# A change to a kernel

A Trainium2 kernel in Tile for eight cores. Each change is traced through the code before it is run; then its result is given, and at the end why.

## The inputs

From the reference program:

~~~python
D_MODEL = 1024
BATCH = 1
SEQ = 1024
DEPTH = 1
PLE_DIM = 256
D_MIX = D_MODEL
GDN_HEADS = 4
GDN_DK = 128
GDN_DV = 128
GDN_QK_W = GDN_HEADS * GDN_DK
GDN_V_W = GDN_HEADS * GDN_DV
GDN_CONV = 4
GDN_CHUNK = 64
CONF_CH = D_MIX - GDN_V_W
CONF_WIDTH = 31
N_GROUPS = 8
EXPERTS_PER_GROUP = 8
N_EXPERTS = N_GROUPS * EXPERTS_PER_GROUP
TOP_K = 2
D_EXPERT = 256
MOE_BLOCK = 128
EPS = 1e-6
IN_COLS = 2 * GDN_QK_W + 2 * GDN_V_W + 2 * GDN_HEADS + 2 * CONF_CH
kernel_name = 'hybrid_gdn_conformer_hmoe_block'
_drawn_inputs = setup_float32
def setup_float32(seed: int = 0) -> dict:
    key = jax.random.key(0)
    ks = jax.random.split(key, 24)
    f32 = jnp.float32
    def nrm(k, shape, scale):
        return jax.random.normal(k, shape, f32) * scale
    def gain(k, shape):
        return 1.0 + 0.05 * jax.random.normal(k, shape, f32)
    dt = jnp.exp(jax.random.uniform(ks[5], (DEPTH, GDN_HEADS), f32, np.log(1e-3), np.log(1e-1)))
    return {
        'x': nrm(ks[0], (BATCH, SEQ, D_MODEL), 1.0),
        'p': nrm(ks[1], (DEPTH, BATCH, SEQ, PLE_DIM), 1.0),
        'g_mix': gain(ks[2], (DEPTH, D_MODEL)),
        'w_in': nrm(ks[3], (DEPTH, D_MODEL, IN_COLS), D_MODEL ** -0.5),
        'w_conv_qkv': nrm(ks[4], (DEPTH, GDN_CONV, 2 * GDN_QK_W + GDN_V_W), GDN_CONV ** -0.5),
        'a_log': jnp.log(jax.random.uniform(ks[6], (DEPTH, GDN_HEADS), f32, 1.0, 16.0)),
        'dt_bias': dt + jnp.log(-jnp.expm1(-dt)),
        'g_gdn_out': gain(ks[7], (DEPTH, GDN_DV)),
        'b_glu': nrm(ks[8], (DEPTH, 2 * CONF_CH), 0.02),
        'w_conv_dw': nrm(ks[9], (DEPTH, CONF_WIDTH, CONF_CH), CONF_WIDTH ** -0.5),
        'b_conv_dw': nrm(ks[10], (DEPTH, CONF_CH), 0.02),
        'ln_conv_g': gain(ks[11], (DEPTH, CONF_CH)),
        'ln_conv_b': nrm(ks[12], (DEPTH, CONF_CH), 0.02),
        'w_out': nrm(ks[13], (DEPTH, D_MIX, D_MODEL), D_MIX ** -0.5),
        'g_moe': gain(ks[14], (DEPTH, D_MODEL)),
        'w_group_router': nrm(ks[15], (DEPTH, D_MODEL, N_GROUPS), D_MODEL ** -0.5),
        'w_expert_router': nrm(ks[16], (DEPTH, D_MODEL, N_EXPERTS), D_MODEL ** -0.5),
        'w_up': nrm(ks[17], (DEPTH, N_EXPERTS, D_MODEL, 2 * D_EXPERT), D_MODEL ** -0.5),
        'w_down': nrm(ks[18], (DEPTH, N_EXPERTS, D_EXPERT, D_MODEL), D_EXPERT ** -0.5),
        'g_ple': gain(ks[19], (DEPTH, D_MODEL)),
        'w_ple_gate': nrm(ks[20], (DEPTH, D_MODEL, D_MODEL), D_MODEL ** -0.5),
        'w_ple_proj': nrm(ks[21], (DEPTH, PLE_DIM, D_MODEL), PLE_DIM ** -0.5),
        'g_final': gain(ks[22], (D_MODEL,)),
    }
def setup_float32(seed=0):
    import zlib
    import numpy as np
    out = dict(_drawn_inputs(seed))
    spreads = {}
    factors = {'b_glu': 3.714, 'ln_conv_b': 4.496, 'g_ple': 6.908}
    for name, (base, spread) in spreads.items():
        noise = np.random.default_rng([zlib.crc32(name.encode()), seed]).standard_normal(out[name].shape)
        drawn = base * np.exp(spread * noise) if base else spread * noise
        out[name] = __import__('jax').numpy.asarray(drawn.astype(out[name].dtype))
    for name, factor in factors.items():
        out[name] = (out[name] * factor).astype(out[name].dtype)
    return out
def setup_inputs():
    return {k: jnp.asarray(v).astype(jnp.bfloat16) for k, v in setup_float32(0).items()}
~~~

## The kernel

This version passes the check below. Parts that the changes do not touch are left out, as marked.

~~~python
import math
import concourse.bass as bass
from concourse import mybir
from concourse.masks import make_identity
from concourse.libnrt import PhysicalAddress, get_dma_mask_from_physical, logical_to_physical_core_id
A = mybir.AluOpType
F = mybir.ActivationFunctionType
X = mybir.AxisListType
f32 = mybir.dt.float32
bf = mybir.dt.bfloat16
u32 = mybir.dt.uint32
ALL = [list(range(8))]
EPS = 1e-6
# ... lines 14 to 20 left out
def kernel(tc, ins, outs):
    nc = tc.nc
    out = outs[0]
    V, S, G, T = nc.vector, nc.scalar, nc.gpsimd, nc.tensor
# ... lines 25 to 30 left out
    vhd = V.snap(vpid // 2)
# ... lines 32 to 34 left out
    with P0c as P0, PSc as PS:
        def ps(tag="ps"):
            return PS.tile([128, 512], f32, name=tag, tag=tag, bufs=5 if tag == "ps" else 3)
        def psb(tag="ps"):
            return PS.tile([128, 1024], bf, name=tag + "b", tag=tag, bufs=5 if tag == "ps" else 3)
        def a2a(o, i, pat="R P S F -> S P R F", rep=False):
            with tc.collective(replica_groups=ALL, shared_outs=[o], sems=1) as cc:
                (recv,) = cc.sems
                if rep:
                    inc = cc.remote_dma_broadcast_einops(o, i, remote_sem=recv, repeat=pat)
                else:
                    inc = cc.remote_dma_broadcast_einops(o, i, remote_sem=recv, rearrange=pat)
                cc.wait_inc(recv, inc, acquire=[o])
# ... lines 48 to 52 left out
        xo = t("xo", [128, 1024])
        po = t("po", [128, 256])
        mixc = t("mixc", [128, 8, 64])
        mixg = t("mixg", [128, 8, 64])
        ident = t("ident", [128, 128])
        vT = t("vT", [128, 24], f32)
        gmoe, gple = vT[:, 0:8], vT[:, 8:16]
        epsc = t("epsc", [128, 1], f32)
# ... lines 61 to 65 left out
        mhalf = t("mhalf", [128, 8], f32)
# ... lines 67 to 72 left out
        q1 = lambda n, s, d=bf: P1.tile(s, d, name=n)
        f2 = lambda n: P1.tile([128, 512], f32, name=n, tag="f2", bufs=4)
        PEc = tc.sbuf_pool(name="pe", bufs=1, side="right")
        PE_ = PEc.__enter__()
        qe = lambda n, s, d=bf: PE_.tile(s, d, name=n)
        wo = q1("wo", [128, 8, 1024])
        xm = PE_.tile([128, 4, 1024], bf, name="xm", tag="xmdw")
        xh = qe("xh", [32, 1024])
        wi = qe("wi", [128, 6, 8, 128])
        wba = qe("wba", [128, 8, 8])
# ... lines 83 to 86 left out
        al4 = q1("al4", [128, 4])
# ... lines 88 to 95 left out
        S.dma_start(out=vA[0:8, :], in_=ins["g_mix"][0].rearrange("(k p) -> k p", p=128))
        for i in range(4):
            nc.sync.dma_start(out=xm[:, i, :], in_=x[bass.ds(j * 512 + 128 * i, 128), :])
        S.dma_start(out=wba[:], in_=wik[:, :, 2048:2056])
        S.dma_start(out=al4[:], in_=ins["a_log"][:, :].broadcast_to([128, 4]))
        S.dma_start(out=dt4[:], in_=ins["dt_bias"][:, :].broadcast_to([128, 4]))
        nc.sync.dma_start(out=xh[:], in_=x[bass.ds(j * 480, 32), :])
        ldw(0)
        nc.sync.dma_start(
# ... lines 105 to 111 stand in the diff
        for a in range(2):
            nc.sync.dma_start(out=vB[26 + a : 27 + a, :], in_=ins["b_glu"][:, bass.ds(hd * 128 + 512 * a, 128)])
# ... lines 114 to 135 left out
        sel4 = q1("sel4", [128, 64])
# ... lines 137 to 143 left out
        onef = q1("onef", [128, 128], f32)
# ... lines 145 to 148 left out
        jcol = q1("jcol", [128, 1], f32)
        V.tensor_copy(jcol[:], two[:, bass.ds(vj, 1)])
        ss = q1("ss", [128, 8], f32)
        V.memset(ss[:], 1024.0)
        gA = qe("gA", [128, 20], f32)
        pv = psb("pf")
        T.transpose(pv[:, 0:8], vA[0:8, :], ident[0:8, 0:8])
        V.tensor_copy(gA[:, 0:8], pv[:, 0:8])
        n1 = qe("n1", [128, 8, 544])
        jk_ = lambda: P1.tile([128, 1024], bf, name="junk", tag="f2", bufs=4)
        def tr_x(src, P, c0, w):
            pt = psb()
            for k in range(8):
                T.transpose(pt[:, k * 128 : k * 128 + w], src[:, k * 128 : k * 128 + 128], ident[0:P, 0:P])
            V.tensor_tensor(
                n1[:, :, c0 : c0 + w],
                pt[:].rearrange("p (k t) -> p k t", k=8)[:, :, 0:w],
                gA[:, 0:8].unsqueeze(2).broadcast_to([128, 8, w]),
# ... lines 167 to 198 stand in the diff
        sel(t3, [[64, 2], [1, 64]], A.is_ge, 0, -1)
        sel(t3, [[-64, 2], [0, 64]], A.is_ge, 0, 1)
# ... lines 201 to 219 left out
        for li in range(6):
# ... lines 221 to 226 left out
        oc = q1("oc", [128, 128])
# ... lines 228 to 236 left out
        kT, qT = kq[:, 0, :], kq[:, 1, :]
        vt = q1("vt", [128, 512])
        dq = qe("dq", [128, 12, 128])
        ba = q1("ba", [128, 4, 8], f32)
        sc = q1("sc", [128, 64], f32)
        bet, y, ay, g = sc[:, 0:4], sc[:, 4:8], sc[:, 8:12], sc[:, 12:16]
        eg = sc[:, 24:40]
        sk, br2, sq, ngc = sc[:, 40:44], sc[:, 44:48], sc[:, 48:52], sc[:, 52:56]
# ... lines 245 to 247 left out
        Dm = q1("Dm", [128, 512], f32)
        Dm3 = Dm[:].rearrange("p (i c) -> p i c", i=4)
        LT = q1("LT", [128, 4, 128])
        qkT = q1("qkT", [128, 4, 128])
        Tm = q1("Tm", [128, 4, 128])
        Um = q1("Um", [128, 4, 128])
        Mb = q1("Mb", [128, 6, 4, 128])
        nP = q1("nP", [128, 4, 128])
        vk = q1("vk", [128, 4, 256])
        kd = q1("kd", [128, 2, 4, 128])
        dg = q1("dg", [128, 8, 128])
        vB2 = qe("vB2", [128, 4], f32)
        vCT = qe("vCT", [128, 32], f32)
        bcv, ggo, bu, bgh = vB2[:, 0:1], vB2[:, 1:2], vB2[:, 2:3], vB2[:, 3:4]
# ... lines 262 to 264 left out
        fz = lambda n: P1.tile([128, 512], f32, name=n, tag="fz", bufs=3)
# ... lines 266 to 279 left out
        cT = q1("cT", [128, 8, 64])
        uw = q1("uw", [128, 4, 256])
# ... lines 282 to 285 left out
        Qd = q1("Qd", [128, 512])
        Qe = q1("Qe", [128, 512])
        Yt = q1("Yt", [128, 512])
        zs = q1("zs", [128, 512])
# ... lines 290 to 296 left out
        V.memset(e128[:], 16.0 * 128.0 * EPS)
        exc = tc.collective(replica_groups=ALL, shared_outs=[Sall[:], mixc[:], mixg[:]], sems=3)
# ... lines 299 to 314 stand in the diff
                    if k == 0:
                        tile[0] = ps("pf" if b else "ps")
                    T.matmul(tile[0][:, 0:272], lhsT=wi[:, b, k, :], rhs=n1[:, k, c], start=(k == 0), stop=(k == 7))
                return [(1, lambda k=k: one(k)) for k in range(8)]
            def rawev(b, hf, tile):
                c = slice(272 * hf, 272 * hf + 272)
                return lambda: V.tensor_tensor(raw[:, b, c], tile[0][:, 0:272], R[:, c], A.mult)
            pcs = {}
            def conv4m(b, i):
                if i == 0:
                    pcs[b] = ps("pf" if b else "ps")
                db = [1, 0, 2][b]
                T.matmul(pcs[b][:], lhsT=dq[:, 3 * i + db, :], rhs=raw[:, b, 29 + i : 29 + i + 512], start=(i == 0), stop=(i == 3))
            ths = {}
            def conv4t(b):
                ths[b] = f2("th")
                S.activation(ths[b][:], pcs[b][:], F.Tanh, scale=0.5)
# ... lines 332 to 417 stand in the diff
            conv4t(0)
            V.tensor_scalar(bet, bet, 0.5, 0.5, A.mult, A.add)
            pD = ps()
            for i in range(4):
# ... lines 422 to 436 stand in the diff
            for i in range(4):
                T.matmul(pG[:, 128 * i : 128 * i + 128], lhsT=kT[:, 128 * i : 128 * i + 128], rhs=kT[:, 128 * i : 128 * i + 128], start=True, stop=True)
            ptk = psb("pf")
            for i in range(4):
                T.transpose(ptk[:, 128 * i : 128 * i + 128], kT[:, 128 * i : 128 * i + 128], ident[:])
# ... lines 442 to 450 stand in the diff
            V.tensor_scalar(sk, pk[:, 0:4], 4 * EPS, None, A.add)
# ... lines 452 to 458 stand in the diff
                    V.scalar_tensor_tensor(LT[:, i, :], pG[:, 128 * i : 128 * i + 128], br2[:, i : i + 1], Dm3[:, i, :], A.mult, A.mult)
                lmb = lambda li: lm[:, li, :].unsqueeze(1).broadcast_to([128, 2, 128])
# ... lines 461 to 518 stand in the diff
                    V.tensor_copy(vT[:], pvb[:, 0:24])
                    V.tensor_copy(vB2[:], pvb[:, 24:28])
# ... lines 521 to 548 stand in the diff
                    T.matmul(pU[:, 0:256], lhsT=Um[:, i, :], rhs=vk[:, i, :], start=True, stop=True)
                    if i % 2:
                        S.activation(uw[:, i, :], pU[:, 0:256], F.Copy, scale=br2[:, i : i + 1])
# ... lines 552 to 558 stand in the diff
                        i = 2 * gp + m
                        T.matmul(pA[:, 128 * m : 128 * m + 128], lhsT=uw[:, i, 128:256], rhs=kd[:, h, i, :], start=False, stop=(m == 1), skip_group_check=True)
                    dst = AT[:, h, 2 * gp : 2 * gp + 2, :].rearrange("p i c -> p (i c)")
                    if h:
# ... lines 563 to 573 stand in the diff
                pks[n] = ps()
                T.matmul(pks[n][:, 0:128], lhsT=kd[:, h, i, :], rhs=uw[:, i, 0:128], start=True, stop=(n == 0))
            def xfm(n):
                i, h = n // 2, n % 2
                pX1 = ps()
# ... lines 579 to 596 stand in the diff
                T.matmul(pks[n][:, 0:128], lhsT=AT[:, h, i, :], rhs=Xp[:, n, :], start=False, stop=True)
                S.activation(Xp[:, n + 1, :], pks[n][:, 0:128], F.Copy)
# ... lines 599 to 695 stand in the diff
        PW = PWc.__enter__()
        wd[0] = PW.tile([128, 8, 2, 1024], bf, name="wd")
        G.tensor_copy(wd[0][0:1, 0:4, 0, 0:1], mixg[0:1, 0:4, 0:1])
# ... lines 699 to 713 stand in the diff
            st = q2_("st", [128, 24], f32)
# ... lines 715 to 741 left out
            def build_O(q):
                src = ps_[:].rearrange("p (c i) -> p c i", c=8)[:, :, 2 * q : 2 * q + 2]
# ... lines 744 to 762 left out
            ptp = psb("pf")
# ... lines 764 to 769 left out
            pz2 = [ps("pf"), ps("pf")]
# ... lines 771 to 797 left out
            with tc.collective(replica_groups=ALL, shared_outs=[r[:] for r in Xr], sems=4) as cc:
                incs = []
                for q in range(4):
# ... lines 801 to 814 left out
                    incs.append(cc.remote_dma_broadcast_einops(Xr[q][:].rearrange("p r k f -> p r (k f)"), Xs[:].rearrange("p r k f -> p r (k f)"), remote_sem=cc.sems[q], rearrange="R P S F -> S P R F"))
                for q in range(4):
                    cc.wait_inc(cc.sems[q], incs[q], acquire=[Xr[q][:]])
# ... lines 818 to 824 left out
            pc2 = [ps("pf"), ps("pf")]
# ... lines 826 to 922 left out
                pct = ps("pf")
# ... lines 924 to 953 left out
            pwm2 = ps("pf")
# ... lines 955 to 983 left out
            pwm3 = ps("pf")
# ... lines 985 to 1004 left out
            of = P2.tile([128, 1024], bf, name="of", tag="xrof")
            oa = [P2.tile([128, 8, 256], bf, name="oa%d" % n, tag="xs", bufs=4) for n in range(4)]
            with tc.collective(replica_groups=ALL, shared_outs=[o[:] for o in oa], sems=4) as cc:
# ... lines 1008 to 1010 left out
                for arm in tc.SwitchCoreId([mybir.EngineType.Pool]):
# ... lines 1012 to 1015 left out
                    for n in range(4):
                        cc.remote_dma(
                            oa[n][:, rank, :], of[:, 256 * n : 256 * n + 256],
                            remote_sem=cc.sems[n], pid=d0.pnc, routing_id=d0.rid, dma_engine_mask=masks[rank],
                        )
                    if rank == 0:
                        for n in range(4):
                            cc.wait_inc(cc.sems[n], sum(m.bit_count() for m in masks), acquire=[oa[n][:]])
# ... lines 1024 to 1030 left out
~~~

## The check

Each version is built for the chip and then run in the instruction-level simulator with its race detector on. The run must end, and the outputs must be finite and agree with the reference within bounds. A version can fail by a data race, a semaphore race, a deadlock, NaN or inf, wrong values, a read of memory that it has not written, or a refusal by the build. The simulator fills memory that was never written with NaN and refuses most reads of bytes that still belong to an earlier tile. Tile gives a tile its slot at its first write; tiles of one tag take their slots in the order in which the code first writes them, while other ready work may be reordered; a deadlock over slots is found when the kernel is built.

## Change 1, to the kernel above

~~~diff
--- before.py
+++ after.py
@@ -105,7 +105,7 @@
             out=vA[8:20, :],
             in_=ins["w_conv_qkv"][0].rearrange("i (b c) -> (i b) c", b=3)[:, bass.ds(hd * 128, 128)],
         )
-        for b in range(1, 6):
+        for b in (2, 4, 3, 1, 5):
             ldw(b)
         nc.sync.dma_start(out=vB[24:25, :], in_=ins["b_conv_dw"][:, :])
         nc.sync.dma_start(out=vB[25:26, :], in_=ins["g_gdn_out"][:, :])
@@ -167,32 +167,16 @@
                 A.mult,
             )
         for i in range(4):
+            if i == 3:
+                tr_x(xh[:], 32, 0, 32)
             tr_x(xm[:, i, :], 128, 32 + 128 * i, 128)
             S.activation(jk_()[:, :], xm[:, i, :], F.Square, accum_out=ss[:, i : i + 1])
-        tr_x(xh[:], 32, 0, 32)
         S.activation(jk_()[0:32, :], xh[:], F.Square, accum_out=ss[0:32, 4:5])
-        pba = ps("pf")
-        for i in range(4):
-            for k in range(8):
-                T.matmul(pba[:, 8 * i : 8 * i + 8], lhsT=n1[:, k, 32 + 128 * i : 160 + 128 * i], rhs=wba[:, k, :], start=(k == 0), stop=(k == 7))
         rs = q1("rs", [128, 8], f32)
-        S.activation(rs[:], ss[:], F.Ln, bias=epsc[:], scale=1.0 / 1024)
-        S.activation(rs[:], rs[:], F.Exp, scale=-0.5)
-        V.tensor_tensor(rs[:, 4:5], rs[:, 4:5], jcol[:], A.mult)
         dR_ = f2("dR")
         dR = dR_[:].rearrange("p (i c) -> p i c", i=4)
         dRh = qe("dRh", [32, 32], f32)
-        for i in range(4):
-            V.tensor_scalar(dR[:, i, :], ident[:], rs[:, i : i + 1], None, A.mult)
-        V.tensor_scalar(dRh[:], ident[0:32, 0:32], rs[0:32, 4:5], None, A.mult)
         R = qe("R", [128, 544], f32)
-        pR = ps("pf")
-        for i in range(4):
-            T.matmul(pR[:, 128 * i : 128 * i + 128], lhsT=onef[:], rhs=dR[:, i, :], start=True, stop=True)
-        pRh = ps("pf")
-        T.matmul(pRh[:, 0:32], lhsT=onef[0:32, :], rhs=dRh[:], start=True, stop=True)
-        S.activation(R[:, 32:544], pR[:], F.Copy)
-        S.activation(R[:, 0:32], pRh[:, 0:32], F.Copy)
         tri = q1("tri", [128, 128])
         G.memset(tri[:], 1.0)
         t3 = tri[:].rearrange("p (b c) -> p b c", b=2)
@@ -299,16 +283,35 @@
         cc = exc.__enter__()
         with tc.manual_schedule(engines={mybir.EngineType.PE, mybir.EngineType.DVE, mybir.EngineType.Activation}):
             class Fill:
-                def __init__(self, items):
-                    self.items, self.pos = items, 0
+                def __init__(self):
+                    self.items, self.pos, self.q, self.done = [], 0, [], set()
                 def take(self, n):
                     while self.pos < len(self.items):
-                        kind, fn = self.items[self.pos]
-                        if kind and n <= 0:
+                        w, fn = self.items[self.pos]
+                        if w and n <= 0:
                             return
-                        n -= kind
+                        n -= w
+                        self.pos += 1
                         fn()
-                        self.pos += 1
+                def slot(self, n=1):
+                    for _ in range(n):
+                        if self.q:
+                            name, fn = self.q.pop(0)
+                            fn()
+                            self.done.add(name)
+                def need(self, name):
+                    while name not in self.done:
+                        if self.q:
+                            self.slot()
+                        else:
+                            assert self.pos < len(self.items), name
+                            self.take(1)
+                def group(self, mms, parts, after=()):
+                    for x in after:
+                        self.items.append((0, lambda x=x: self.need(x)))
+                    self.items += mms
+                    self.items.append((0, lambda: self.q.extend(parts)))
+            FL = Fill()
             def mm8(b, hf, tile):
                 c = slice(272 * hf, 272 * hf + 272)
                 def one(k):
@@ -332,86 +335,130 @@
             def conv4v(b):
                 dst = vt[:] if b == 2 else kq[:, b, :]
                 V.scalar_tensor_tensor(dst, ths[b][:], 1.0, pcs[b][:], A.add, A.mult)
-            pvq = psb("pf")
+            pba = ps("pf")
+            pwx = ps()
+            def baproj(i):
+                for k in range(8):
+                    T.matmul(pba[:, 8 * i : 8 * i + 8], lhsT=n1[:, k, 32 + 128 * i : 160 + 128 * i], rhs=wba[:, k, :], start=(k == 0), stop=(k == 7))
+            def warm(n, w=512):
+                for _ in range(n):
+                    T.matmul(pwx[:, 0:w], lhsT=ident[:], rhs=xm[:, 0, 0:w], start=True, stop=True)
+            warm(2)
+            baproj(0)
+            warm(2)
+            baproj(1)
+            warm(3)
+            pvq = psb()
             T.transpose(pvq[:, 0:20], vA[0:20, :], ident[0:20, 0:20])
-            V.tensor_tensor(ba[:], pba[:, 0:32].rearrange("p (i c) -> p i c", c=8), rs[:, 0:4].unsqueeze(2).broadcast_to([128, 4, 8]), A.mult)
+            baproj(2)
+            warm(1)
             V.tensor_copy(gA[:, 8:20], pvq[:, 8:20])
-            for db in (1, 0, 2):
+            for db in (1, 2, 0):
                 G.tensor_tensor(
                     dq[:].rearrange("p (i b) c -> p b i c", b=3)[:, db],
                     ident[:].unsqueeze(1).broadcast_to([128, 4, 128]),
                     gA[:, 8:20].rearrange("p (i b) -> p b i", b=3)[:, db].unsqueeze(2).broadcast_to([128, 4, 128]),
                     A.mult,
                 )
+            tk = [[None], [None]]
+            for kind, fn in mm8(0, 0, tk[0]):
+                fn()
+            baproj(3)
             S.activation(al4[:], al4[:], F.Exp)
+            S.activation(rs[:], ss[:], F.Ln, bias=epsc[:], scale=1.0 / 1024)
+            S.activation(rs[:], rs[:], F.Exp, scale=-0.5)
+            for i in range(2):
+                S.activation(dR[:, i, :], ident[:], F.Copy, scale=rs[:, i : i + 1])
             V.tensor_copy(sc[:, 20:21], dt4[:, bass.ds(vhd, 1)])
+            V.tensor_copy(sc[:, 21:22], al4[:, bass.ds(vhd, 1)])
+            V.tensor_tensor(rs[:, 4:5], rs[:, 4:5], jcol[:], A.mult)
+            for i in (2, 3):
+                V.tensor_scalar(dR[:, i, :], ident[:], rs[:, i : i + 1], None, A.mult)
+            V.tensor_scalar(dRh[:], ident[0:32, 0:32], rs[0:32, 4:5], None, A.mult)
+            pR, pRh = ps("pf"), ps("pf")
+            for i in range(4):
+                T.matmul(pR[:, 128 * i : 128 * i + 128], lhsT=onef[:], rhs=dR[:, i, :], start=True, stop=True)
+            T.matmul(pRh[:, 0:32], lhsT=onef[0:32, :], rhs=dRh[:], start=True, stop=True)
+            V.tensor_tensor(ba[:], pba[:, 0:32].rearrange("p (i c) -> p i c", c=8), rs[:, 0:4].unsqueeze(2).broadcast_to([128, 4, 8]), A.mult)
             V.tensor_scalar(y.unsqueeze(2), ba[:, :, bass.ds(vhd + 4, 1)], sc[:, 20:21], None, A.add)
             V.scalar_tensor_tensor(ay, y, -1.0, y, A.mult, A.max)
             S.activation(ay, ay, F.Exp, scale=-1.0)
             S.activation(ay, ay, F.Ln, bias=1.0)
+            S.activation(R[:, 32:544], pR[:], F.Copy)
+            S.activation(R[:, 0:32], pRh[:, 0:32], F.Copy)
+            S.preload_act_table_set("exp_and_others")
             V.tensor_copy(bet.unsqueeze(2), ba[:, :, bass.ds(vhd, 1)])
-            V.tensor_copy(sc[:, 21:22], al4[:, bass.ds(vhd, 1)])
-            tk = [[None], [None]]
             for kind, fn in mm8(0, 1, tk[1]):
                 fn()
             V.scalar_tensor_tensor(g, y, 0.0, ay, A.max, A.add)
             V.tensor_scalar(g, g, sc[:, 21:22], -1.0, A.mult, A.mult)
-            rawev(0, 1, tk[1])()
-            for kind, fn in mm8(0, 0, tk[0]):
-                fn()
-            S.activation(bet, bet, F.Tanh, scale=0.5)
             V.tensor_copy(gb[:, 0], g)
             V.tensor_tensor(gl[:], g, gb[:, 0], A.subtract)
             V.tensor_copy(gb[:, 1], gl[:])
             rawev(0, 0, tk[0])()
+            rawev(0, 1, tk[1])()
+            S.activation(bet, bet, F.Tanh, scale=0.5)
             for i in range(4):
                 V.tensor_scalar(gt[:, 0, i, :], tri[:], g[:, i : i + 1], None, A.mult)
                 V.tensor_scalar(gt[:, 1, i, :], tri[:], gl[:, i : i + 1], None, A.mult)
-            tv, tq_, tz_ = [[None], [None]], [[None], [None]], [None]
-            tgt, tut = [[None], [None]], [[None], [None]]
             pg = ps()
             for a in range(2):
                 for x_, mk in enumerate((tri[:], sbd[:], hsel[:, 0, :], hsel[:, 1, :])):
                     T.matmul(pg[:, 4 * x_ : 4 * x_ + 4], lhsT=mk, rhs=gb[:, a], start=(a == 0 and x_ == 0), stop=(a == 1 and x_ == 3), skip_group_check=True)
             S.activation(eg, pg[:, 0:16], F.Exp)
+            tiles = {n: [None] for n in ("v1", "v0", "g1", "g0", "u1", "u0", "q1", "q0", "z")}
+            tg, tu, zt = {}, {}, {}
             def z_one(k):
                 if k == 0:
-                    tz_[0] = ps("pf")
-                T.matmul(tz_[0][:], lhsT=wi[:, 5, k, :], rhs=n1[:, k, 32:544], start=(k == 0), stop=(k == 7))
-            tg = {}
-            def zev():
-                zr = fz("zr")
-                V.tensor_tensor(zr[:], tz_[0][:], R[:, 32:544], A.mult)
-                tz = fz("tz")
-                S.activation(tz[:], zr[:], F.Tanh, scale=0.5)
-                V.scalar_tensor_tensor(zs[:], tz[:], 1.0, zr[:], A.add, A.mult)
-            def gev(hf):
+                    tiles["z"][0] = ps("pf")
+                T.matmul(tiles["z"][0][:], lhsT=wi[:, 5, k, :], rhs=n1[:, k, 32:544], start=(k == 0), stop=(k == 7))
+            def z_a():
+                zt["r"] = fz("zr")
+                V.tensor_tensor(zt["r"][:], tiles["z"][0][:], R[:, 32:544], A.mult)
+            def z_b():
+                zt["t"] = fz("tz")
+                S.activation(zt["t"][:], zt["r"][:], F.Tanh, scale=0.5)
+            def z_c():
+                V.scalar_tensor_tensor(zs[:], zt["t"][:], 1.0, zt["r"][:], A.add, A.mult)
+            def g_a(hf):
+                tg[hf] = fz("tg")
+                V.tensor_tensor(tg[hf][:, 0:272], tiles["g%d" % hf][0][:, 0:272], R[:, 272 * hf : 272 * hf + 272], A.mult)
+            def g_b(hf):
+                S.activation(tg[hf][:, 0:272], tg[hf][:, 0:272], F.Tanh, scale=0.5, bias=bgh)
+            def u_a(hf):
+                tu[hf] = fz("tu")
+                V.tensor_tensor(tu[hf][:, 0:272], tiles["u%d" % hf][0][:, 0:272], R[:, 272 * hf : 272 * hf + 272], A.mult)
+                G.tensor_scalar(tu[hf][:, 0:272], tu[hf][:, 0:272], bu, None, A.add)
+            def u_b(hf):
                 c = slice(272 * hf, 272 * hf + 272)
-                tg[hf] = fz("tg")
-                V.tensor_tensor(tg[hf][:, 0:272], tgt[hf][0][:, 0:272], R[:, c], A.mult)
-                S.activation(tg[hf][:, 0:272], tg[hf][:, 0:272], F.Tanh, scale=0.5, bias=bgh)
-            def uev(hf):
-                c = slice(272 * hf, 272 * hf + 272)
-                tu = fz("tu")
-                V.tensor_tensor(tu[:, 0:272], tut[hf][0][:, 0:272], R[:, c], A.mult)
-                S.activation(tu[:, 0:272], tu[:, 0:272], F.Identity, bias=bu)
-                V.scalar_tensor_tensor(u[:, c], tg[hf][:, 0:272], 1.0, tu[:, 0:272], A.add, A.mult)
-            grp = [
-                (mm8(2, 1, tv[1]), rawev(2, 1, tv[1])),
-                (mm8(2, 0, tv[0]), rawev(2, 0, tv[0])),
-                (mm8(1, 1, tq_[1]), rawev(1, 1, tq_[1])),
-                (mm8(1, 0, tq_[0]), rawev(1, 0, tq_[0])),
-                ([(1, lambda k=k: z_one(k)) for k in range(8)], zev),
-                (mm8(4, 1, tgt[1]), lambda: gev(1)),
-                (mm8(3, 1, tut[1]), lambda: uev(1)),
-                (mm8(4, 0, tgt[0]), lambda: gev(0)),
-                (mm8(3, 0, tut[0]), None),
-            ]
-            items, ev = [], None
-            for mms, fn in grp:
-                items += mms[:2] + ([(0, ev)] if ev else []) + mms[2:]
-                ev = fn
-            FL = Fill(items)
+                V.scalar_tensor_tensor(u[:, c], tg[hf][:, 0:272], 1.0, tu[hf][:, 0:272], A.add, A.mult)
+                if hf == 0:
+                    V.tensor_scalar(u[:, 0:32], u[:, 0:32], jcol[:], None, A.mult)
+            def u_c(b):
+                V.tensor_copy(u2[0:64, b, 2:544], u[64 * b : 64 * b + 64, 2:544])
+                V.tensor_copy(u2[64:128, b, 2:543], u[64 * b : 64 * b + 64, 3:544])
+            pcv = [None]
+            def tap(g_):
+                if g_ == 0:
+                    pcv[0] = ps("pf")
+                for b in range(2):
+                    T.matmul(pcv[0][64 * b : 64 * b + 64, :], lhsT=dw2[:, b, g_, :], rhs=u2[:, b, 2 + 2 * g_ : 514 + 2 * g_], start=(g_ == 0), stop=(g_ == 15), tile_position=(0, 64 * b))
+            FL.group(mm8(2, 1, tiles["v1"]), [("v1", rawev(2, 1, tiles["v1"]))])
+            FL.group(mm8(2, 0, tiles["v0"]), [("v0", rawev(2, 0, tiles["v0"]))])
+            FL.group(mm8(4, 1, tiles["g1"]), [("g1", lambda: g_a(1))], ["v1"])
+            FL.group([(2, lambda i=i: conv4m(2, i)) for i in range(4)], [("c2", lambda: conv4t(2)), ("vt", lambda: conv4v(2))], ["v0"])
+            FL.group(mm8(3, 1, tiles["u1"]), [("u1", lambda: u_a(1))], ["g1"])
+            FL.group(mm8(4, 0, tiles["g0"]), [("g0", lambda: g_a(0))], ["vt"])
+            FL.group(mm8(3, 0, tiles["u0"]), [("u0", lambda: u_a(0))], ["u1"])
+            FL.group(
+                mm8(1, 1, tiles["q1"]),
+                [("q1", rawev(1, 1, tiles["q1"])), ("gb1", lambda: g_b(1)), ("ub1", lambda: u_b(1)), ("gb0", lambda: g_b(0)), ("ub0", lambda: u_b(0))],
+                ["g0"],
+            )
+            FL.group(mm8(1, 0, tiles["q0"]), [("q0", rawev(1, 0, tiles["q0"])), ("uc0", lambda: u_c(0)), ("u2", lambda: u_c(1))], ["u0"])
+            FL.group([(2, lambda k=k: z_one(k)) for k in range(8)], [("z", z_a), ("zb", z_b), ("zs", z_c)], ["q1"])
+            FL.group([(2, lambda i=i: conv4m(1, i)) for i in range(4)], [("c1", lambda: conv4t(1)), ("qT", lambda: conv4v(1))], ["q0"])
+            FL.group([(2, lambda g_=g_: tap(g_)) for g_ in range(16)], [], ["z", "qT", "u2"])
             FL.take(2)
             for i in range(4):
                 conv4m(0, i)
@@ -422,15 +469,11 @@
                 T.matmul(pD[:, 128 * i : 128 * i + 128], lhsT=kst[:], rhs=gt[:, 0, i, :], start=True, stop=False)
                 T.matmul(pD[:, 128 * i : 128 * i + 128], lhsT=kst[:], rhs=gt[:, 1, i, :], start=False, stop=False)
                 T.matmul(pD[:, 128 * i : 128 * i + 128], lhsT=ident[:], rhs=neg[:], start=False, stop=True)
-            FL.take(3)
+            FL.take(4)
             conv4v(0)
             S.activation(Dm[:], pD[:], F.Exp)
-            def vkk(i):
-                S.activation(vk[:, i, 128:256], k4[:, i, :], F.Copy, scale=ngc[:, i : i + 1])
             def vkv(i):
                 S.activation(vk[:, i, 0:128], ptv[:, 128 * i : 128 * i + 128], F.Copy, scale=sq[:, i : i + 1])
-            def kd1(i):
-                S.activation(kd[64:128, 1, i, :], k4[64:128, i, :], F.Copy, scale=eg[64:128, 4 + i : 5 + i])
             k2 = P1.tile([128, 512], bf, name="k2", tag="kq2")
             V.tensor_tensor(k2[:], kT, kT, A.mult)
             pG = ps()
@@ -442,9 +485,9 @@
             k4 = ptk[:, 0:512].rearrange("p (i c) -> p i c", i=4)
             V.tensor_scalar(ngc, eg[:, 0:4], -1.0, None, A.mult)
             for i in range(4):
-                vkk(i)
-            kd1(0)
-            kd1(1)
+                S.activation(vk[:, i, 128:256], k4[:, i, :], F.Copy, scale=ngc[:, i : i + 1])
+            for i in range(4):
+                S.activation(kd[64:128, 1, i, :], k4[64:128, i, :], F.Copy, scale=eg[64:128, 4 + i : 5 + i])
             pk = ps()
             for i in range(4):
                 T.matmul(pk[:, i : i + 1], lhsT=k2[:, 128 * i : 128 * i + 128], rhs=ones[:, 0:1], start=True, stop=True)
@@ -452,7 +495,6 @@
             V.reciprocal(br2, sk)
             V.tensor_tensor(br2, br2, bet, A.mult)
             G.tensor_tensor(sq, sk, phalf[:, 0:4], A.pow)
-            pt0 = [None, None]
             for gp in range(2):
                 r = slice(2 * gp, 2 * gp + 2)
                 for i in (2 * gp, 2 * gp + 1):
@@ -461,58 +503,65 @@
                 V.tensor_tensor(Mb[:, 0, r], LT[:, r], lmb(0), A.mult)
                 V.tensor_tensor(Um[:, r], ident[:].unsqueeze(1).broadcast_to([128, 2, 128]), Mb[:, 0, r], A.subtract)
                 V.tensor_tensor(Mb[:, 1, r], LT[:, r], lmb(1), A.mult)
-                FL.take(5 if gp else 9)
-                pt0[gp] = psb()
-                for i in (2 * gp, 2 * gp + 1):
-                    T.transpose(pt0[gp][:, 128 * (i % 2) : 128 * (i % 2) + 128], Um[:, i, :], ident[:])
-                S.activation(Tm[:, r].rearrange("p i c -> p (i c)"), pt0[gp][:, 0:256], F.Copy)
-                kd1(2 + gp)
+            V.tensor_tensor(kd[0:64, 0], k4[0:64], eg[0:64, 4:8].unsqueeze(2).broadcast_to([64, 4, 128]), A.mult)
             for li in range(2, 6):
                 G.tensor_tensor(Mb[:, li], LT[:], lm[:, li, :].unsqueeze(1).broadcast_to([128, 4, 128]), A.mult)
             G.tensor_tensor(dg[:], ident[:].unsqueeze(1).broadcast_to([128, 8, 128]), eg[:, 8:16].unsqueeze(2).broadcast_to([128, 8, 128]), A.mult)
             dE = P1.tile([128, 4, 128], bf, name="dE", tag="kq2")
             G.tensor_tensor(dE[:], ident[:].unsqueeze(1).broadcast_to([128, 4, 128]), eg[:, 0:4].unsqueeze(2).broadcast_to([128, 4, 128]), A.mult)
-            V.tensor_tensor(kd[0:64, 0], k4[0:64], eg[0:64, 4:8].unsqueeze(2).broadcast_to([64, 4, 128]), A.mult)
-            FA = [0, 0, 1, 1, 1, 2]
-            FB = [0, 0, 1, 3, 3, 4]
-            for li in range(1, 6):
-                pPs, pTs, pXs = {}, {}, {}
-                for gp in range(2):
-                    r = slice(2 * gp, 2 * gp + 2)
-                    pPs[gp] = ps()
+            dwu = PE_.tile([128, 4096], bf, name="dwu", tag="xmdw")
+            dw2 = dwu[:, 0:2048].rearrange("p (b g c) -> p b g c", b=2, g=16)
+            u2 = dwu[:, 2048:3136].rearrange("p (b t) -> p b t", b=2)
+            def Um0T(gp):
+                r = slice(2 * gp, 2 * gp + 2)
+                pt0 = psb()
+                for i in (2 * gp, 2 * gp + 1):
+                    T.transpose(pt0[:, 128 * (i % 2) : 128 * (i % 2) + 128], Um[:, i, :], ident[:])
+                S.activation(Tm[:, r].rearrange("p i c -> p (i c)"), pt0[:, 0:256], F.Copy)
+            pTs = {}
+            def lvP(li, gp):
+                r = slice(2 * gp, 2 * gp + 2)
+                pP = ps()
+                for ii in range(2):
+                    i = 2 * gp + ii
+                    T.matmul(pP[:, 128 * ii : 128 * ii + 128], lhsT=Mb[:, li, i, :], rhs=Tm[:, i, :], start=True, stop=True)
+                S.activation(nP[:, r, :].rearrange("p i c -> p (i c)"), pP[:, 0:256], F.Copy, scale=-1.0)
+                if li < 5:
+                    pTs[gp] = ps()
+                    for ii in range(2):
+                        T.matmul(pTs[gp][:, 128 * ii : 128 * ii + 128], lhsT=ident[:], rhs=Tm[:, 2 * gp + ii, :], start=(ii == 0), stop=False, skip_group_check=True)
+            def lvT(li, gp):
+                r = slice(2 * gp, 2 * gp + 2)
+                if li < 5:
                     for ii in range(2):
                         i = 2 * gp + ii
-                        T.matmul(pPs[gp][:, 128 * ii : 128 * ii + 128], lhsT=Mb[:, li, i, :], rhs=Tm[:, i, :], start=True, stop=True)
-                    S.activation(nP[:, r, :].rearrange("p i c -> p (i c)"), pPs[gp][:, 0:256], F.Copy, scale=-1.0)
-                FL.take(FA[li])
+                        T.matmul(pTs[gp][:, 128 * ii : 128 * ii + 128], lhsT=Um[:, i, :], rhs=nP[:, i, :], start=False, stop=(ii == 1), skip_group_check=True)
+                pX = ps()
+                for ii in range(2):
+                    i = 2 * gp + ii
+                    T.matmul(pX[:, 128 * ii : 128 * ii + 128], lhsT=nP[:, i, :], rhs=Um[:, i, :], start=True, stop=True)
                 if li < 5:
-                    for gp in range(2):
-                        pTs[gp] = ps()
-                        for ii in range(2):
-                            T.matmul(pTs[gp][:, 128 * ii : 128 * ii + 128], lhsT=ident[:], rhs=Tm[:, 2 * gp + ii, :], start=(ii == 0), stop=False, skip_group_check=True)
-                for gp in range(2):
-                    r = slice(2 * gp, 2 * gp + 2)
-                    if li < 5:
-                        for ii in range(2):
-                            i = 2 * gp + ii
-                            T.matmul(pTs[gp][:, 128 * ii : 128 * ii + 128], lhsT=Um[:, i, :], rhs=nP[:, i, :], start=False, stop=(ii == 1), skip_group_check=True)
-                    pXs[gp] = ps()
-                    for ii in range(2):
-                        i = 2 * gp + ii
-                        T.matmul(pXs[gp][:, 128 * ii : 128 * ii + 128], lhsT=nP[:, i, :], rhs=Um[:, i, :], start=True, stop=True)
-                    if li < 5:
-                        S.activation(Tm[:, r, :].rearrange("p i c -> p (i c)"), pTs[gp][:, 0:256], F.Copy)
-                    V.tensor_tensor(Um[:, r, :], pXs[gp][:, 0:256].rearrange("p (i c) -> p i c", i=2), Um[:, r, :], A.add)
-                if li == 1:
-                    conv4m(2, 0)
-                    conv4m(2, 1)
+                    S.activation(Tm[:, r, :].rearrange("p i c -> p (i c)"), pTs[gp][:, 0:256], F.Copy)
+                V.tensor_tensor(Um[:, r, :], pX[:, 0:256].rearrange("p (i c) -> p i c", i=2), Um[:, r, :], A.add)
+            FL.take(11)
+            Um0T(0)
+            FL.take(4)
+            lvP(1, 0)
+            FL.take(1)
+            Um0T(1)
+            FL.take(2)
+            for li in range(1, 6):
+                if li > 1:
+                    lvP(li, 0)
+                    FL.take(3)
+                lvT(li, 0)
+                FL.slot()
+                lvP(li, 1)
+                FL.take(3)
+                lvT(li, 1)
+                FL.slot()
                 if li == 2:
-                    conv4m(2, 2)
-                    conv4m(2, 3)
-                    conv4t(2)
-                    conv4v(2)
-                if li == 3:
-                    FL.take(FB[li])
+                    FL.need("vt")
                     pvb = psb("pf")
                     T.transpose(pvb[:, 0:28], vB[0:28, :], ident[0:28, 0:28])
                     T.transpose(pvb[:, 64:96], vC[:], ident[0:32, 0:32])
@@ -521,28 +570,23 @@
                     V.tensor_copy(vCT[:], pvb[:, 64:96])
                     V.tensor_scalar(vT[:, 16:24], vT[:, 16:24], 0.5, None, A.mult)
                     V.tensor_scalar(vB2[:, 3:4], vB2[:, 3:4], 0.5, None, A.mult)
-                if li == 4:
+                    for hf in range(2):
+                        G.tensor_tensor(
+                            dwu[:, 1024 * hf : 1024 * hf + 1024].rearrange("p (a c) -> p a c", a=16),
+                            sel4[:].unsqueeze(1).broadcast_to([128, 16, 64]),
+                            vCT[:, 16 * hf : 16 * hf + 16].unsqueeze(2).broadcast_to([128, 16, 64]),
+                            A.mult,
+                        )
+                    G.memset(u2[64:128, :, 543:544], 0.0)
+                if li == 3:
                     ptv = psb("pf")
                     for i in range(4):
                         T.transpose(ptv[:, 128 * i : 128 * i + 128], vt[:, 128 * i : 128 * i + 128], ident[:])
-                    FL.take(FB[li])
                     vkv(0)
-                if li == 5:
-                    FL.take(FB[li])
                     vkv(1)
+                if li == 4:
                     vkv(2)
                     vkv(3)
-            dwu = PE_.tile([128, 4096], bf, name="dwu", tag="xmdw")
-            dw2 = dwu[:, 0:2048].rearrange("p (b g c) -> p b g c", b=2, g=16)
-            u2 = dwu[:, 2048:3136].rearrange("p (b t) -> p b t", b=2)
-            for hf in range(2):
-                G.tensor_tensor(
-                    dwu[:, 1024 * hf : 1024 * hf + 1024].rearrange("p (a c) -> p a c", a=16),
-                    sel4[:].unsqueeze(1).broadcast_to([128, 16, 64]),
-                    vCT[:, 16 * hf : 16 * hf + 16].unsqueeze(2).broadcast_to([128, 16, 64]),
-                    A.mult,
-                )
-            G.memset(u2[64:128, :, 543:544], 0.0)
             def mk_uw(gp):
                 for i in (2 * gp, 2 * gp + 1):
                     pU = ps()
@@ -552,7 +596,7 @@
                     else:
                         V.tensor_scalar(uw[:, i, :], pU[:, 0:256], br2[:, i : i + 1], None, A.mult)
             def mk_AT(gp):
-                for h in range(2):
+                for h in (1, 0):
                     pA = ps()
                     T.matmul(pA[:, 0:256], lhsT=ident[:], rhs=dg[:, 4 * h + 2 * gp : 4 * h + 2 * gp + 2, :], start=True, stop=False, skip_group_check=True)
                     for m in range(2):
@@ -563,11 +607,6 @@
                         V.tensor_copy(dst, pA[:, 0:256])
                     else:
                         S.activation(dst, pA[:, 0:256], F.Copy)
-            pcv = ps("pf")
-            def taps(lo, hi):
-                for g_ in range(lo, hi):
-                    for b in range(2):
-                        T.matmul(pcv[64 * b : 64 * b + 64, :], lhsT=dw2[:, b, g_, :], rhs=u2[:, b, 2 + 2 * g_ : 514 + 2 * g_], start=(g_ == 0), stop=(g_ == 15), tile_position=(0, 64 * b))
             pks = {}
             def kdm(n):
                 i, h = n // 2, n % 2
@@ -579,18 +618,15 @@
                 T.matmul(pX1[:, 0:128], lhsT=AT[:, h, i, :], rhs=Xf[:, n, :], start=True, stop=True)
                 S.activation(Xf[:, n + 1, :], pX1[:, 0:128], F.Copy)
             mk_uw(0)
+            FL.take(1)
             mk_uw(1)
-            for i in range(4):
-                conv4m(1, i)
+            FL.take(3)
             kdm(0)
             S.activation(Xp[:, 1, :], pks[0][:, 0:128], F.Copy)
             mk_AT(0)
-            FL.take(3)
+            kdm(1)
             mk_AT(1)
-            kdm(1)
             FL.take(2)
-            conv4t(1)
-            conv4v(1)
             q2 = P1.tile([128, 512], bf, name="q2", tag="kq2")
             for n in range(1, 8):
                 i, h = n // 2, n % 2
@@ -599,97 +635,104 @@
                 if n < 7:
                     kdm(n + 1)
                 xfm(n - 1)
-                if n == 3:
+                FL.slot(2)
+                if n == 4:
                     pE = ps("pf")
                     T.matmul(pE[:], lhsT=ones[:], rhs=dE[:].rearrange("p i c -> p (i c)"), start=True, stop=True)
-                    G.tensor_tensor(q2[:], qT, qT, A.mult)
-                    pGq = ps("pf")
-                    for i in range(4):
-                        T.matmul(pGq[:, 128 * i : 128 * i + 128], lhsT=kT[:, 128 * i : 128 * i + 128], rhs=qT[:, 128 * i : 128 * i + 128], start=True, stop=True)
-                    V.tensor_tensor(qkT[:].rearrange("p i c -> p (i c)"), pGq[:], Dm[:], A.mult)
-                    V.tensor_tensor(Qd[:], qT, pE[:], A.mult)
-                elif n == 6:
-                    pQ = ps("pf")
-                    for i in range(4):
-                        T.matmul(pQ[:, 128 * i : 128 * i + 128], lhsT=uw[:, i, 128:256], rhs=qkT[:, i, :], start=True, stop=True)
-                    V.tensor_tensor(Qe[:], Qd[:], pQ[:], A.add)
+                    egb = f2("egb")
+                    V.tensor_copy(egb[:], pE[:])
                 else:
                     FL.take(3)
             inc0 = cc.remote_dma_broadcast_einops(Sall[:], Xp[:, 8, :], remote_sem=cc.sems[0], repeat="R P F -> S P R F")
             cc.wait_inc(cc.sems[0], inc0, acquire=[Sall[:]])
             ldue([2], Sall[0:1, 0, 0:1])
+            FL.need("zs")
+            FL.need("qT")
+            G.tensor_tensor(q2[:], qT, qT, A.mult)
+            S.preload_act_table_set("natural_log_exp_and_others")
+            pGq = ps()
+            for i in range(4):
+                T.matmul(pGq[:, 128 * i : 128 * i + 128], lhsT=kT[:, 128 * i : 128 * i + 128], rhs=qT[:, 128 * i : 128 * i + 128], start=True, stop=True)
+            V.tensor_tensor(qkT[:].rearrange("p i c -> p (i c)"), pGq[:], Dm[:], A.mult)
+            V.tensor_tensor(Qd[:], qT, egb[:], A.mult)
+            FL.need("u2")
+            FL.take(4)
+            pQ = ps()
+            for i in range(4):
+                T.matmul(pQ[:, 128 * i : 128 * i + 128], lhsT=uw[:, i, 128:256], rhs=qkT[:, i, :], start=True, stop=True)
+            V.tensor_tensor(Qe[:], Qd[:], pQ[:], A.add)
+            po_ = ps()
+            for i in range(4):
+                T.matmul(po_[:, 128 * i : 128 * i + 128], lhsT=uw[:, i, 0:128], rhs=qkT[:, i, :], start=(i == 0), stop=False, skip_group_check=True)
+            FL.take(4)
             pY = ps()
             for n in range(8):
                 T.matmul(pY[:, 64 * n : 64 * n + 64], lhsT=Xf[:, n, :], rhs=Qe[:, 64 * n : 64 * n + 64], start=True, stop=True)
             S.activation(Yt[:], pY[:], F.Copy)
-            po_ = ps()
-            for i in range(4):
-                T.matmul(po_[:, 128 * i : 128 * i + 128], lhsT=uw[:, i, 0:128], rhs=qkT[:, i, :], start=(i == 0), stop=False, skip_group_check=True)
             for n in range(8):
                 T.matmul(po_[:, 64 * n : 64 * n + 64], lhsT=Xp[:, n, :], rhs=Qe[:, 64 * n : 64 * n + 64], start=False, stop=False, skip_group_check=True)
+            FL.take(8)
             pM = ps()
             T.matmul(pM[:], lhsT=e128[:], rhs=q2[:], start=True, stop=False)
-            pl_ = S.preload_act_table_set("natural_log_exp_and_others")
-            FL.take(12)
             V.tensor_scalar(Sin[:], Sall[:, bass.ds(vsl, 1), :].rearrange("p a b -> p (a b)"), jcol[:], None, A.mult)
             T.matmul(po_[:], lhsT=Sin[:], rhs=Yt[:], start=False, stop=True, skip_group_check=True)
             S.activation(o2[:], po_[:], F.Square)
             V.scalar_tensor_tensor(oz[:], po_[:], ggo, zs[:], A.mult, A.mult)
-            FL.take(5)
+            FL.take(99)
+            V.tensor_scalar(cT[:].rearrange("p a b -> p (a b)"), pcv[0][:], 0.5, bcv, A.mult, A.add)
+            inc2 = cc.remote_dma_broadcast_einops(mixc[:], cT[:], remote_sem=cc.sems[1], rearrange="R P S F -> S P R F")
             T.matmul(pM[:], lhsT=o128[:], rhs=o2[:], start=False, stop=True)
-            FL.take(99)
             fr = f2("fr")
             S.activation(fr[:], pM[:], F.Ln, bias=eps2c[:])
             S.activation(frb[:], fr[:], F.Exp, scale=-0.5)
             yg = q1("yg", [128, 8, 64])
             V.tensor_tensor(yg[:].rearrange("p a b -> p (a b)"), oz[:], frb[:], A.mult)
-            uev(0)
-            V.tensor_scalar(u[:, 0:32], u[:, 0:32], jcol[:], None, A.mult)
-            for b in range(2):
-                V.tensor_copy(u2[0:64, b, 2:544], u[64 * b : 64 * b + 64, 2:544])
-                V.tensor_copy(u2[64:128, b, 2:543], u[64 * b : 64 * b + 64, 3:544])
-            taps(0, 16)
             inc1 = cc.remote_dma_broadcast_einops(mixg[:], yg[:], remote_sem=cc.sems[2], rearrange="R P S F -> S P R F")
-            S.activation(cT[:].rearrange("p a b -> p (a b)"), pcv[:], F.Identity, bias=bcv, scale=0.5)
-            inc2 = cc.remote_dma_broadcast_einops(mixc[:], cT[:], remote_sem=cc.sems[1], rearrange="R P S F -> S P R F")
-            cc.wait_inc(cc.sems[2], inc1, acquire=[mixg[:]])
             cc.wait_inc(cc.sems[1], inc2, acquire=[mixc[:]])
+            phs = [ps("pf"), ps("pf")]
+            for n in range(2):
+                T.matmul(phs[n][:], lhsT=ident[:], rhs=xo[:, 512 * n : 512 * n + 512], start=True, stop=False)
+            pww = ps()
+            for _ in range(6):
+                T.matmul(pww[:], lhsT=ident[:], rhs=wo[:, 0, 0:512], start=True, stop=True)
             c2 = q1("c2", [128, 512])
             mc = mixc[:].rearrange("p a b -> p (a b)")
             V.tensor_tensor(c2[:], mc, mc, A.mult)
             pS = ps("pf")
-            for h in range(4):
-                T.matmul(pS[:, 0:128], lhsT=oc[:], rhs=mc[:, 128 * h : 128 * h + 128], start=(h == 0), stop=(h == 3))
             for a, src in ((0, mc), (1, c2[:])):
                 for h in range(4):
-                    T.matmul(pS[:, 128 + a : 129 + a], lhsT=src[:, 128 * h : 128 * h + 128], rhs=oc[:, 0:1], start=(h == 0), stop=(h == 3))
+                    T.matmul(pS[:, 128 * a : 128 * a + 128], lhsT=oc[:], rhs=src[:, 128 * h : 128 * h + 128], start=(h == 0), stop=(h == 3))
             lt_ = P1.tile([128, 512], f32, name="lt", tag="fz", bufs=3)
-            mu = lt_[:, 0:128]
-            V.tensor_copy(lt_[:, 0:130], pS[:, 0:130])
-            v1, v2 = lt_[:, 130:131], lt_[:, 131:132]
-            V.tensor_tensor(v1, lt_[:, 128:129], lt_[:, 128:129], A.mult)
-            V.tensor_tensor(v1, lt_[:, 129:130], v1, A.subtract)
-            V.tensor_scalar(v1, v1, 0.0, EPS, A.max, A.add)
-            G.tensor_tensor(v1, v1, mhalf[:, 0:1], A.pow)
-            dl = lt_[:, 256:384]
+            mu, v1 = lt_[:, 0:128], lt_[:, 128:256]
+            V.tensor_copy(mu, pS[:, 0:128])
+            V.tensor_tensor(v1, mu, mu, A.mult)
+            V.tensor_tensor(v1, pS[:, 128:256], v1, A.subtract)
+            V.tensor_scalar(v1, v1, 0.0, None, A.max)
+            S.activation(v1, v1, F.Ln, bias=epsc[:])
+            S.activation(v1, v1, F.Exp, scale=-0.5)
+            S.preload_act_table_set("exp_and_others")
             cnb_ = P1.tile([128, 512], f32, name="cnb", tag="fz", bufs=3)
             cnb = cnb_[:].rearrange("p (i c) -> p i c", i=4)
             cn_ = P1.tile([128, 512], f32, name="cn", tag="fz", bufs=3)
             cn = cn_[:].rearrange("p (i c) -> p i c", i=4)
             V.tensor_tensor(cn, mc.rearrange("p (h c) -> p h c", h=4), mu.unsqueeze(1).broadcast_to([128, 4, 128]), A.subtract)
-            V.tensor_scalar(dl, ident[:], v1, None, A.mult)
-            pS2 = ps("pf")
-            T.matmul(pS2[:, 0:128], lhsT=onef[:], rhs=dl, start=True, stop=True)
-            for h in range(4):
-                V.scalar_tensor_tensor(cn[:, h, :], cn[:, h, :], vT[:, 16 + h : 17 + h], pS2[:, 0:128], A.mult, A.mult)
+            cc.wait_inc(cc.sems[2], inc1, acquire=[mixg[:]])
+            for n in range(2):
+                for h in range(4):
+                    T.matmul(phs[n][:], lhsT=mixg[:, 2 * h : 2 * h + 2, :], rhs=wo[:, h, 512 * n : 512 * n + 512], start=False, stop=False)
             tl_ = P1.tile([128, 512], f32, name="tl", tag="f2", bufs=4)
             tl = tl_[:].rearrange("p (i c) -> p i c", i=4)
             yc = q1("yc", [128, 4, 128])
             for h in range(4):
+                V.scalar_tensor_tensor(cn[:, h, :], cn[:, h, :], vT[:, 16 + h : 17 + h], v1, A.mult, A.mult)
+                G.tensor_scalar(cnb[:, h, :], cn[:, h, :], vT[:, 20 + h : 21 + h], None, A.add)
                 S.activation(tl[:, h, :], cn[:, h, :], F.Tanh, bias=vT[:, 20 + h : 21 + h])
-                V.tensor_scalar(cnb[:, h, :], cn[:, h, :], vT[:, 20 + h : 21 + h], None, A.add)
+            for _ in range(4):
+                T.matmul(pww[:], lhsT=ident[:], rhs=wo[:, 0, 0:512], start=True, stop=True)
             for h in range(4):
                 V.scalar_tensor_tensor(yc[:, h, :], tl[:, h, :], 1.0, cnb[:, h, :], A.add, A.mult)
+                for n in range(2):
+                    T.matmul(phs[n][:], lhsT=yc[:, h, :], rhs=wo[:, 4 + h, 512 * n : 512 * n + 512], start=False, stop=(h == 3))
         exc.__exit__(None, None, None)
         PEc.__exit__(None, None, None)
         PWc = tc.sbuf_pool(name="pw", bufs=1, side="right", reuse_waits="tile")
@@ -699,15 +742,6 @@
         G.tensor_copy(wu[0:1, 3:5, 0, 0:1], mixg[0:1, 0:2, 0:1])
         for l, e in ((ldd, 0), (ldd, 1), (ldd, 2), (ldu, 3), (ldd, 3), (ldu, 4)):
             l(e)
-        phs = [ps("pf"), ps("pf")]
-        for n in range(2):
-            T.matmul(phs[n][:], lhsT=ident[:], rhs=xo[:, 512 * n : 512 * n + 512], start=True, stop=False)
-        for n in range(2):
-            for h in range(4):
-                T.matmul(phs[n][:], lhsT=mixg[:, 2 * h : 2 * h + 2, :], rhs=wo[:, h, 512 * n : 512 * n + 512], start=False, stop=False)
-        for n in range(2):
-            for h in range(4):
-                T.matmul(phs[n][:], lhsT=yc[:, h, :], rhs=wo[:, 4 + h, 512 * n : 512 * n + 512], start=False, stop=(h == 3))
         P1c.__exit__(None, None, None)
         with tc.sbuf_pool(name="p2", bufs=1, reuse_waits="tile") as P2:
             q2_ = lambda n, s, d=bf: P2.tile(s, d, name=n)
~~~

### Trace

1. Hunks in order.
 - Weight loads: `for b in (2, 4, 3, 1, 5)` reorders five DMAs into `wi`.
 - Norm block: `tr_x(xh...)` moves inside the loop. `pba`, the `rs` activations, `dR`, `pR` and `R` move into the manual-schedule block.
 - `Fill` gains a queue `q`, a set `done`, and `slot`, `need` and `group`.
 - Opening: `pwx` (ps) for warming, `baproj`, `pvq` on ps, then `dR`, `pR`/`pRh` (pf) and `R`.
 - Fillers: `gev`/`uev`/`zev` become `g_a`, `g_b`, `u_a`, `u_b`, `z_a`, `z_b`, `z_c`, with tiles of tag "fz" (3 slots).
 - Inverse levels: `lvP`/`lvT`; `dwu` (tag "xmdw") moves earlier.
 - Chain: `mk_AT` order, `egb` (f2), `FL.slot(2)`.
 - Tail: `pGq`, `pQ`, `po_`, taps, the two mix exchanges, layer norm on `v1` of 128 columns, and `phs` matmuls moved in.

2. Load order. All six blocks are still loaded: 0, then 2, 4, 3, 1, 5. The set {1..5} is complete, and each load writes its own block of `wi`. This closes at once.

3. Is `n1` written before `baproj`? `tr_x(xm[:, i, :], 128, 32 + 128 * i, 128)` covers columns 32 to 543, and `tr_x(xh[:], 32, 0, 32)` covers 0 to 31. `baproj(0)` reads 32 to 159 and `mm8(0,0)` reads 0 to 271; both follow those writes in the code. `warm` reads `xm[:, 0, 0:512]`, loaded by DMA. `pwx` is written and never read, so nothing reads stale bytes there.

4. First pf tiles. `pv` is drained into `gA`. `pba`, `pR` and `pRh` then take three slots. `ba` drains `pba`, and the two `S.activation(R...)` lines drain the others, all before the first `FL.take(2)` writes tile "v1". The opening holds.

5. `take` by hand. `self.pos += 1` now comes before `fn()`, so a `need` inside an item may call `take` again without repeating the item. Weight-0 items run even when n <= 0. Items: v1 x8, v0 x8, need v1, g1 x8, need v0, conv4m(2) x4 of weight 2, need g1, u1 x8, need vt, g0 x8, need u1, u0 x8, need g0, q1 x8, and so on. The re-entry is sound.

6. Positions reached. `take(2)`, `take(4)` and `take(11)` total 17: v1 and v0 finish, "v1" is popped by need, and one g1 matmul is issued. `take(4)`, `take(1)` and `take(2)` complete g1, and need v0 pops "v0". In level 1 the first `slot` pops "g1"; `take(3)` issues two conv4m(2). In level 2 the other two are issued, the slot pops "c2", three u1 matmuls follow, and the slot pops "vt".

7. Is `bu` ready for `u_a(1)`, and `bgh` for `g_b(1)`? `vB2` is written by DVE in `if li == 2`. "u1" is queued only during level 3, where u1 goes to 6 and then 8 matmuls, and its slot pops it there. The new `G.tensor_scalar(tu[hf]...)` is SBUF to SBUF with a pointer scalar, legal on GpSimd. The order closes.

8. Are three pf slots enough around `pvb`? At that point "u1" holds one slot, `pvb` takes one, "c2" is drained by `vt`, and `ptk` has had its last read at `V.tensor_tensor(kd[0:64, 0]...)`. Two are live at once, so this closes.

9. "fz" slots: are three enough for the split gate pieces? The line is `fz = lambda n: P1.tile([128, 512], f32, name=n, tag="fz", bufs=3)`. `g_a(hf)` first writes `tg[hf]`; `u_a(hf)` first writes `tu[hf]`; both are last read by `u_b(hf)`. The queue is first in, first out (`self.q.pop(0)`), and the groups extend it in the order g1, c2, vt, u1, g0, u0, q1, gb1, ub1, gb0, ub0.
 - "g1" (level 1): `tg[1]`, one slot.
 - "u1" (level 3): `tu[1]`, two slots.
 - "g0" (level 5, after its eighth matmul): `tg[0]`, three slots.
 - "u0": `tu[0]`, a fourth tile.

10. Is any of the three freed before "u0"? `tg[1]` and `tu[1]` are freed by `u_b(1)`, and `tg[0]` by `u_b(0)`. "ub1" enters `q` only after q1's eight matmuls, and sits behind "u0" in any case. After level 5, u0 has 5 matmuls. `take(1)` and `take(3)` finish it, queue "u0" and issue one q1; `take(2)` brings q1 to 3. In trip n = 1 of the chain, `FL.slot(2)` pops "u0", with "gb1" and "ub1" not yet queued. No pop timing can change this order.

11. Can the scheduler lift `u_b(1)` above `u_a(0)`? The code stands inside `tc.manual_schedule(engines={... PE, ... DVE, ... Activation})`. `V.tensor_tensor(tu[hf]...)` and `V.scalar_tensor_tensor(u[:, c]...)` are both DVE instructions, and the Trainium skill states that the VectorE queue is strict FIFO. `u_a(0)` waits for a slot released only by `u_b(1)`, which stands behind it on the same queue and also needs `g_b(1)`, on ScalarE. That is a cycle.

12. Did the old code avoid it? There the order was gev(1), uev(1), gev(0), with `tg[1]` and `tu` freed in uev(1) before `gev(0)` wrote. At most two were live in that stretch, which agrees with `bufs=3`.

13. Remaining places, briefly. `dwu` first writes at level 2, after the last `xm` read in `warm`, so tag "xmdw" turns over. In the tail, the two column groups of `pS` run one after the other, and each feeds DVE after its stop. `phs` (2) and `pS` (1) fit pf once `pcv` is drained by `cT`. No other fault found there precedes step 11.

14. Weighing. The cycle on "fz" is certain: four tiles are live in three slots, and the releases stand behind the blocked write in a fixed order. Lines left out cannot alter the printed `bufs=3` or the queue order. The forecast is a slot deadlock, found when the kernel is built, at the first write of `tu[0]`.

Verdict before the run: it deadlocks (chance of passing: 4 in 100).

### Result

The version deadlocked.

~~~text
concourse.bass_interp.DeadlockException: Deadlock detected!
Tile tu_838 (needed by I-839, InstTensorTensor from kernel.py::430) is waiting for a slot of tag 'fz' of pool 'p1' (bufs=3); all of that tag's slots are held by tg_613, tg_773, tu_715.
Tile pf_876 (needed by I-877, InstMatmult from kernel.py::641) is waiting for a slot of tag 'pf' (without tag= or offset=, a tile's tag is its name) of pool 'ps' (bufs=3); all of that tag's slots are held by pf_766, pf_801, pf_853.
If the tiles on a line above must be live at the same time, raise bufs= for their tag or give some of them another tag.
Core 0, ins I-840, InstTensorScalarPtr from kernel.py::431 deadlocked waiting for instruction I-839, InstTensorTensor from kernel.py::430 to complete in instruction I-840
Core 0, ins I-862, InstTensorTensor from kernel.py::324 deadlocked waiting for instruction I-839, InstTensorTensor from kernel.py::430 to start in instruction I-862
Core 0, ins I-874, InstTensorScalarPtr from kernel.py::434 deadlocked waiting for instruction I-862, InstTensorTensor from kernel.py::324 to start in instruction I-874
Core 0, ins I-879, InstTensorCopy from kernel.py::643 deadlocked waiting for instruction I-877, InstMatmult from kernel.py::641 to complete in instruction I-879
Core 0, ins I-879, InstTensorCopy from kernel.py::643 deadlocked waiting for instruction I-874, InstTensorScalarPtr from kernel.py::434 to start in instruction I-879
Core 0, ins I-880, InstMatmult from kernel.py::633 deadlocked waiting for instruction I-877, InstMatmult from kernel.py::641 to start in instruction I-880
Core 0, ins I-881, InstActivation from kernel.py::634 deadlocked waiting for instruction I-880, InstMatmult from kernel.py::633 to complete in instruction I-881
Core 0, ins I-883, InstMatmult from kernel.py::614 deadlocked waiting for instruction I-880, InstMatmult from kernel.py::633 to start in instruction I-883
[cut]
~~~

## Trying a fix

Steps 9 to 11 found it: tu_838 is tu[0], needed by I-839; tg_613, tu_715 and tg_773 are tg[1], tu[1] and tg[0]. The pf line follows from it. "gb1" and "ub1" must leave the queue before "u0"; moving them to u1's group costs no memory.

~~~diff
--- before.py
+++ after.py
@@ -448,10 +448,10 @@
             FL.group(mm8(4, 1, tiles["g1"]), [("g1", lambda: g_a(1))], ["v1"])
             FL.group([(2, lambda i=i: conv4m(2, i)) for i in range(4)], [("c2", lambda: conv4t(2)), ("vt", lambda: conv4v(2))], ["v0"])
-            FL.group(mm8(3, 1, tiles["u1"]), [("u1", lambda: u_a(1))], ["g1"])
+            FL.group(mm8(3, 1, tiles["u1"]), [("u1", lambda: u_a(1)), ("gb1", lambda: g_b(1)), ("ub1", lambda: u_b(1))], ["g1"])
             FL.group(mm8(4, 0, tiles["g0"]), [("g0", lambda: g_a(0))], ["vt"])
             FL.group(mm8(3, 0, tiles["u0"]), [("u0", lambda: u_a(0))], ["u1"])
             FL.group(
                 mm8(1, 1, tiles["q1"]),
-                [("q1", rawev(1, 1, tiles["q1"])), ("gb1", lambda: g_b(1)), ("ub1", lambda: u_b(1)), ("gb0", lambda: g_b(0)), ("ub0", lambda: u_b(0))],
+                [("q1", rawev(1, 1, tiles["q1"])), ("gb0", lambda: g_b(0)), ("ub0", lambda: u_b(0))],
                 ["g0"],
             )
~~~

"u1" is popped in level 3, "gb1" and "ub1" take level 4's two empty slots, and "g0" keeps its place in level 5. At most two fz tiles are then live. "u0" drains in trip 1 and "q1" in trip 3, so pE finds a pf slot. vB2 is ready from level 2. The remaining risk is a second fault in the long tail that the deadlock hid; no count found there exceeds its slots. Chance of passing: 82 in 100.

The patched version passed the check.

The run confirms that the cycle is gone, that the pf wait went with it, and that the tail behind it passes; the patched version was not run on a chip. The patch cures the fault. It gives up only the late place of "gb1" and "ub1", which now run in level 4. By the same count they could also stand after "g0" in g0's group, with three fz tiles live; that order was not run. "At most two fz tiles" holds for the gate pieces and for `zr` and `tz`, but not for the tail: `lt`, `cnb` and `cn` are three.

## Why change 1 failed

The deciding rule: a tile takes its slot at its first write, and a slot comes back only after the last use of the tile that holds it. With all of the tag's slots held, on an engine that `tc.manual_schedule` keeps in the code's order, the holders' last uses must not all stand behind the write that waits. The order of first writes comes from the check's own text, and the strict FIFO of VectorE from the Trainium skill. Before the change, `uev(1)` freed both of its tiles before `gev(0)` wrote.

On a chip. The build stops while the instructions are being ordered, so no program exists and nothing reaches a chip.

The trace in hindsight. The forecast was right, and by the right cause. Steps 9 to 11 decided it. A recount agrees with step 6 (17 matmuls after the first three takes) and with step 10 (u0 at 5 after level 5, then 8, with q1 at 3). Step 13's clearances past the blocked point, on `pS` and `phs`, were not tested by the failing run; the patched version ran through those lines and passed. Step 2 leaned on a left-out line, the body of `ldw`, and the verdict does not depend on it.

To carry over. When work on tiles of one tag is split into queued parts, count the tiles of the shared tag that are live at each first write, in queue order, against `bufs`. Then check that the part releasing a slot does not wait for the write that needs it, either by standing behind it on the same engine under `tc.manual_schedule` or through waits on other engines.
